# One hybrid state-space and sparse-attention block with routed expert feed-forward layer

A Trainium2 kernel in raw Bass, and a series of changes to it. Each change is traced through the code, then its result is given.

Each engine runs its own program, and the list `TOKENS` gives them one common order of projection units, state-space steps and attention steps. SP streams weights into the 12 slots of `ring`, PE multiplies them into `psum`, and ACT and DVE empty the banks and signal through `proj_free` and other semaphores. After the projections a router picks 4 of 32 experts per token, and a loop of `r * EX2` trips handles two experts per trip. In it PE forms gate and up values in banks 0 and 1, DVE and ACT apply the activation, PE multiplies by the down weights, and DVE adds the combined result to `X`. Every handoff in this loop is a semaphore count that grows with the trip index `i` or the expert index `n`.

## The inputs

The reference program's inputs, by name, type and shape:

~~~text
x: float32 [1, 256, 1024]
mix_norm_w: float32 [1, 1024]
w_in: float32 [1, 1024, 7744]
conv_w: float32 [1, 4, 2048]
conv_b: float32 [1, 2048]
dt_bias: float32 [1, 16]
a_log: float32 [1, 16]
d_skip: float32 [1, 16]
ssm_norm_w: float32 [1, 1024]
cmp_pos_k: float32 [1, 32, 64]
cmp_w1_k: float32 [1, 2048, 128]
cmp_w2_k: float32 [1, 128, 64]
cmp_pos_v: float32 [1, 32, 64]
cmp_w1_v: float32 [1, 2048, 128]
cmp_w2_v: float32 [1, 128, 64]
w_branch_ssm: float32 [1, 1024, 1024]
w_branch_nsa: float32 [1, 1024, 1024]
w_out: float32 [1, 1024, 1024]
ffn_norm_w: float32 [1, 1024]
router_w: float32 [1, 1024, 32]
router_b: float32 [1, 32]
w_gate_up: float32 [1, 32, 1024, 2048]
b_gate_up: float32 [1, 32, 2048]
w_down: float32 [1, 32, 1024, 1024]
b_down: float32 [1, 32, 1024]
final_norm_w: float32 [1024]
~~~

## The kernel

This version passes the check below. Parts that the changes do not touch are left out, as marked.

~~~python
from contextlib import ExitStack
import concourse.bass as bass
from concourse import mybir
F32 = mybir.dt.float32
I32 = mybir.dt.int32
U32 = mybir.dt.uint32
ALU = mybir.AluOpType
ACT = mybir.ActivationFunctionType
AX = mybir.AxisListType
P = 128
D = 1024
SEQ = 256
T = SEQ // P
KT = D // P
HEADS = 16
GROUPS = 4
REP = HEADS // GROUPS
DH = 64
CMP_BLOCK, CMP_STRIDE = 32, 16
NCMP = (SEQ - CMP_BLOCK) // CMP_STRIDE + 1
EXPERTS = 32
TOPK = 4
EPS = 1e-5
NEG = -1e30
CAP = 64
RING = 12
SLOT = 2048
OFF_Z, OFF_XBC, OFF_DT, OFF_Q = 0, 1024, 3072, 3088
OFF_KC, OFF_VC, OFF_KS, OFF_VS, OFF_KW, OFF_VW = 4112, 4368, 4624, 4880, 5136, 5392
OFF_NG, OFF_MG = 5648, 5696
UNITS = ([("xbc", m) for m in range(8)] + [("small", 0), ("kc", 0), ("vc", 0), ("w1k", 0), ("w1v", 0),
# ... lines 32 to 34 left out
NU = len(UNITS)
def token_order():
    u = {x: n for n, x in enumerate(UNITS)}
    out = []
    def unit(kind, m=0):
        out.append(("P", u[(kind, m)]))
    for m in range(8):
        unit("xbc", m)
        if m >= 1:
            out.append(("F", m - 1))
    unit("small")
    out += [("F", 7), ("XD", 0), ("DT", 0)]
    unit("kc")
    out += [("S1", 0)]
    unit("vc")
    out += [("XT", 0)]
    out += [("HID", 0), ("XT", 1), ("HID", 1), ("BT", 0)]
    unit("ks")
    out += [("K2", 0), ("A", 0), ("XT", 2)]
    unit("kw")
    out += [("A", 1), ("XT", 3)]
    unit("vs")
    out += [("Y", 0), ("A", 2), ("ST", 0)]
    unit("vw")
    out += [("Y", 1), ("A", 3), ("ST", 1)]
    for m in range(4):
# ... lines 61 to 64 left out
    unit("z", 1)
    out += [("Y", 7), ("V2", 0), ("CS", 0), ("GY", 0)]
    unit("z", 2)
    out += [("CP", 0), ("GY", 1), ("GN", 0)]
    unit("z", 3)
    out += [("GY", 2), ("GN", 1)]
    k = 0
    for m in range(8):
        unit("mg", m)
        if m == 0:
            out += [("GY", 3), ("GN", 2), ("SC", 0), ("GN", 3)]
        n = 2
        for _ in range(n):
            out += attn_step(k)
            k += 1
    for m in range(4):
        unit("bs", m)
# ... lines 82 to 93 left out
def attn_step(k):
    out = []
    if k + 1 < 16:
        out.append(("SC", k + 1))
    if k < 16:
        out.append(("RW", k))
    if k >= 1:
        out.append(("PV", k - 1))
    if k < 16:
        out.append(("PT", k))
    return out
TOKENS = token_order()
def hybrid_block(nc, x, mix_norm_w, w_in, conv_w, conv_b, dt_bias, a_log, d_skip, ssm_norm_w,
                 cmp_pos_k, cmp_w1_k, cmp_w2_k, cmp_pos_v, cmp_w1_v, cmp_w2_v,
                 w_branch_ssm, w_branch_nsa, w_out, ffn_norm_w, router_w, router_b,
                 w_gate_up, b_gate_up, w_down, b_down, final_norm_w, out):
    with ExitStack() as ctx:
        def sb(name, shape, dt=F32):
            return ctx.enter_context(nc.sbuf_tensor(name, shape, dt))
        def sem(name):
            return ctx.enter_context(nc.semaphore(name))
# ... lines 115 to 128 left out
        X = sb("X", [P, T, D])
        HT = sb("HT", [P, KT, SEQ])
        XC = sb("XC", [P, 16, SEQ])
        YV = sb("YV", [P, 8, SEQ])
        ZS = sb("ZS", [P, 8, SEQ])
        XDT = sb("XDT", [P, 3 * D])
        ST = sb("ST", [P, D])
        E = sb("E", [P, 2, 512])
        GM = sb("GM", [P, 2, P])
        EC = sb("EC", [P, 2, 512])
        CTE = sb("CTE", [P, 2, 512])
        TH = sb("TH", [P, 2, 512])
        QT = sb("QT", [P, 8, SEQ])
        KD = sb("KD", [P, 2, GROUPS, SEQ])
        VT = sb("VT", [P, 2, T, 256])
        PR = sb("PR", [P, P])
        PC = sb("PC", [P, P])
        PH = sb("PH", [P, 96])
        IDN = sb("IDN", [P, P])
        UPP = sb("UPP", [P, P])
        UST = sb("UST", [P, P])
        ONE = sb("ONE", [P, P])
        CM = sb("CM", [P, 256])
        CMC = sb("CMC", [P, T, 16])
        IOI = sb("IOI", [P, P], I32)
        IOT = sb("IOT", [P, P])
        EIO = sb("EIO", [P, EXPERTS])
        TH3 = sb("TH3", [P, 3])
        HM = sb("HM", [P, 8])
        W2K = sb("W2K", [P, 2, DH])
        W2V = sb("W2V", [P, DH])
        DTB = sb("DTB", [P, HEADS])
        ALG = sb("ALG", [P, HEADS])
        DCOL = sb("DCOL", [P, 8])
        RB = sb("RB", [P, EXPERTS])
        SM = sb("SM", [P, T, 64])
        DT = sb("DT", [P, 8, T, HEADS])
        ADT = sb("ADT", [P, T, HEADS])
        CS = sb("CS", [P, T, HEADS])
        DE = sb("DE", [P, HEADS])
        NG = sb("NG", [P, T, 48])
        ss = sb("ss", [P, 8])
        HID = sb("HID", [P, 2, GROUPS, 16])
        BDK = sb("BDK", [P, GROUPS, 2, 16])
        AMX = sb("AMX", [P, 2, 4, 4])
        VBD = part(ST, 0, 2, 8, DH)
        PCS = part(E, 0, T, HEADS, 16)
        PCT = part(E, 512, T, 2, P)
        BTK = part(ZS, 0, GROUPS, P)
        HIDT = part(EC, 0, 2, 5, 64)
        CST = part(GM, 0, 6, T, HEADS)
        RW_ = part(GM, 0, KT, EXPERTS)
        HVR = part(CTE, 0, 2, 2, REP, 16)
        KC2 = part(ZS, 0, GROUPS, SEQ)
        VC2 = part(ZS, 1024, GROUPS, SEQ)
        HN = part(ZS, 0, T, D)
        OT = part(ZS, 0, 8, SEQ)
        GA = part(XC, 0, T, 2048)
        SQ = EC
        SP = part(XDT, 0, 2, 2, 2, 256)
        PTS = part(XDT, 2048, 2, 512)
        MG = part(QT, 0, T, D)
        H2 = part(XC, 0, T, D)
        H2T = part(XC, 2048, KT, SEQ)
        WFF = part(YV, 0, D)
        WFN = part(YV, 1024, D)
        BGU = part(KD, 0, 2048)
        BDN = part(VT, 0, D)
        XTS = part(ZS, 0, KT, 2, CAP)
        SGA = part(ZS, 1024, 512)
        GBU = part(ZS, 1536, 512)
        LBU = part(HT, 0, 512)
        ABU = part(HT, 512, 512)
        ATS = part(HT, 1024, 4, P)
        YSB = part(HT, 1536, 512)
        CTS = part(QT, 0, 2, T, P)
        SPR = part(QT, 512, T, 2, CAP)
        CPR = part(QT, 768, T, 2, P)
        OHE = part(QT, 1280, 2, CAP)
        C2 = part(QT, 1408, 2, T, 2)
        SLT = part(QT, 1424, T, EXPERTS)
        CW = part(QT, 1488, T, EXPERTS)
        MSK = part(QT, 1552, T, EXPERTS)
        LG = part(QT, 1616, T, EXPERTS)
        MX8 = part(QT, 1680, T, 8)
        CWT = part(QT, 1712, T, P)
        OH4 = part(XDT, 0, T, TOPK, EXPERTS)
        OW4 = part(XDT, 256, T, TOPK, EXPERTS)
        RT = part(XDT, 512, 16, T, 8)
        RJ = part(XDT, 1024, T, D)
        IX8 = sb("IX8", [P, T, 8], U32)
        RCI = sb("RCI", [P, 1], I32)
        psum = ctx.enter_context(nc.psum_tensor("psum", [P, 8, 512], F32))
# ... lines 222 to 261 left out
        def slot_view(u, *dims):
            return part(ring, (u % RING) * SLOT, *dims)
        def bank(b, *dims, off=0):
            n = 1
            for d in dims:
                n *= d
            v = psum[:, b, off:off + n]
            if len(dims) == 1:
                return v
            names = "abcde"[:len(dims)]
            return v.rearrange("p (" + " ".join(names) + ") -> p " + " ".join(names),
                               **{c: d for c, d in zip(names[1:], dims[1:])})
        at_unit = {x: n for n, x in enumerate(UNITS)}
        def taken(eng, kind, m=0):
            u = at_unit[(kind, m)]
            eng.wait_ge(proj_free[bank_of[u]], freed[u] + 1)
        class Own:
            def __init__(self, eng, s):
                self.eng, self.s, self.n = eng, s, 0
            def mark(self, ins):
                self.n += 1
                ins.then_inc(self.s, 1)
            def settle(self):
                self.eng.wait_ge(self.s, self.n)
        EX2 = EXPERTS // 2
        def rounds(eng):
            eng.wait_ge(round_ready, 1)
            r = eng.value_load(RCI[0:1, 0:1], min_val=1, max_val=4)
            return r
        block = ctx.enter_context(nc.Block())
        @block.sync
        def _(sp):
            sp.dma_start(X[:], x[0].rearrange("(t p) d -> p t d", p=P)).then_inc(x_in, 16)
            def w_cols(w, c0, n):
                return w[0, :, c0:c0 + n].rearrange("(k p) n -> p k n", p=P)
# ... lines 297 to 313 left out
            def expert(e, n):
                for j in range(RING):
                    sp.wait_ge(unit_done, n * RING + (NU + j - RING + 1))
                    s = (NU + j) % RING
                    if j < 8:
                        src = w_gate_up[0, e, P * j:P * j + P, :].rearrange("(k p) n -> p k n", p=P)
                        dst = part(ring, s * SLOT, 1, 2048)
                    else:
                        src = w_down[0, e, 256 * (j - 8):256 * (j - 8) + 256, :].rearrange("(k p) n -> p k n", p=P)
                        dst = part(ring, s * SLOT, 2, 1024)
                    sp.dma_start(dst, src).then_inc(ring_full[s], 16)
            expert(0, 0)
            r = rounds(sp)
            with sp.Fori(1, r * EXPERTS) as n:
                expert(n % EXPERTS, n)
            sp.wait_ge(norm_ready, 1)
            sp.dma_start(out[0].rearrange("(t p) d -> p t d", p=P), RJ).then_inc(stored, 16)
            sp.wait_ge(stored, 16)
        @block.gpsimd
        def _(pool):
# ... lines 334 to 375 left out
            for kind, k in TOKENS:
                if kind == "XD":
                    pool.wait_ge(th_used, 4)
                    pool.wait_ge(small_in, 16 * 8)
                    for j in range(8):
                        ins = g.tensor_scalar(YV[:, j], XC[:, j], DCOL[:, j:j + 1], None, ALU.mult)
# ... lines 382 to 419 left out
        def _(pe):
            mm = nc.tensor.matmul
            def tr(o, i):
                return nc.tensor.transpose(o, i, IDN[:, :])
# ... lines 424 to 434 left out
            def unit(u):
                kind, m = UNITS[u]
                if kind == "xbc" and m == 0:
                    pe.wait_ge(ht_act, 2)
                    pe.wait_ge(ht_dve, 2)
                pe.wait_ge(ring_full[u % RING], full_at[u])
                b = bank_of[u]
                if freed[u]:
                    pe.wait_ge(proj_free[b], freed[u])
                if kind == "bs" and m == 0:
                    pe.wait_ge(yn_ready, 4)
                if kind == "bn" and m == 0:
                    pe.wait_ge(pv_read, 16)
                if kind == "wo" and m == 0:
                    pe.wait_ge(mt_ready, 4)
                src = {"bs": YV[:], "bn": OT}.get(kind, HT[:])
                if kind in ("xbc", "kc", "vc", "ks", "kw", "q", "z"):
                    w = slot_view(u, KT, 256)
                    for f in range(2):
                        for k in range(KT):
                            ins = mm(bank(b, 2, SEQ)[:, f], w[:, k, P * f:P * f + P], src[:, k, :],
                                     start=(k == 0), stop=(k == KT - 1))
                else:
                    nco = 64 if kind == "small" else 256
                    w = slot_view(u, KT, nco)
                    for t in range(T):
                        for k in range(KT):
                            ins = mm(bank(b, 2, nco)[:, t], src[:, k, P * t:P * t + P], w[:, k, :],
                                     start=(k == 0), stop=(k == KT - 1))
                ins.then_inc(unit_done, 1)
            for kind, k in TOKENS:
# ... lines 466 to 539 left out
                elif kind == "Y":
# ... lines 541 to 562 left out
                    ins.then_inc(y_full, 1)
                elif kind == "GN":
                    pe.wait_ge(sq_ready, k + 1)
                    if k == 0:
# ... lines 567 to 572 left out
                elif kind == "CS":
                    for m in range(4):
                        taken(pe, "q", m)
                    pe.wait_ge(k2_ready, 1)
                    pe.wait_ge(xdt_ready, 4)
# ... lines 578 to 589 left out
                elif kind == "SC":
                    t, j = k // 8, k % 8
                    if k == 0:
                        pe.wait_ge(gm_ready, 8)
                        pe.wait_ge(ecs_done, 4)
                        pe.wait_ge(csb_read, 8)
                        taken(pe, "ks")
                        taken(pe, "kw")
                    else:
                        pe.wait_ge(nm_ready, k)
                    nk = P * (t + 1)
                    for y in range(2):
                        for hh in range(2):
                            s = slice(64 * hh, 64 * hh + 64)
                            ins = mm(psum[:, 3 + hh, 256 * y:256 * y + nk], QT[s, j, P * t:P * t + P],
                                     KD[s, y, j // 2, 0:nk], start=True, stop=True)
                    ins.then_inc(sc_full, 1)
                elif kind == "PT":
# ... lines 608 to 621 left out
                elif kind == "PV":
                    t, j = k // 8, k % 8
                    if k == 0:
                        taken(pe, "vs")
                        taken(pe, "vw")
                        pe.wait_ge(v2_ready, 1)
                        pe.wait_ge(st_ready, 2)
# ... lines 629 to 662 left out
            for t in range(T):
                for k in range(KT):
                    ins = mm(bank(7, EXPERTS, off=EXPERTS * t), H2T[:, k, P * t:P * t + P], RW_[:, k, :],
                             start=(k == 0), stop=(k == KT - 1))
            ins.then_inc(rt_full, 1)
# ... lines 668 to 684 left out
            def gather():
                for k in range(KT):
                    for t in range(T):
                        ins = mm(bank(5 + k // 4, P, off=P * (k % 4)), H2[:, t, P * k:P * k + P],
                                 SPR[:, t].rearrange("p a b -> p (a b)"), start=(t == 0), stop=(t == T - 1))
                ins.then_inc(xte_full, 1)
            def combine(n, s):
                for t in range(T):
                    pe.wait_ge(o_read, 2 * n + t)
                    for h in range(2):
                        r = slice(64 * h, 64 * h + 64)
                        ins = mm(psum[:, 3 + h, :], CTS[r, 1 - s, t], YSB[r, :], start=True, stop=True)
                    ins.then_inc(o_full, 1)
            pe.wait_ge(prep_done, 1)
            gather()
            pe.wait_ge(zero_ready, 1)
            r = rounds(pe)
            with pe.Fori(0, r * EX2) as i:
                for s in range(2):
                    n = i * 2 + s
                    if s == 0:
                        pe.wait_ge(xte_ready, i + 1)
                        pe.wait_ge(prep_done, i + 1)
                    pe.wait_ge(gu_read, n)
                    for c in range(4):
                        mm(psum[64 * (c % 2):64 * (c % 2) + 64, c // 2, :], OHE[0:EXPERTS, s],
                           BGU[0:EXPERTS, 512 * c:512 * c + 512], start=True, stop=False)
                    for k in range(KT):
                        slot = (NU + k) % RING
                        pe.wait_ge(ring_full[slot], n * 16 + (slot_total[slot] + 16))
                        for c in range(4):
                            ins = mm(psum[64 * (c % 2):64 * (c % 2) + 64, c // 2, :], XTS[:, k, s],
                                     ring[:, slot, 512 * c:512 * c + 512], start=False, stop=(k == KT - 1))
                        ins.then_inc(unit_done, 1)
                    pe.wait_ge(at_ready, n)
                    for t in range(T):
                        ins = tr(bank(7, T, P)[:, t], CPR[:, t, s])
                    ins.then_inc(ct_full, 1)
                    pe.wait_ge(y_ready, n + 1)
                    combine(n, s)
                    pe.wait_ge(act_ready, n + 1)
                    pe.wait_ge(ct_ready, n + 1)
                    for jb in range(4):
                        ins = tr(bank(7, 4, P)[:, jb], ABU[:, P * jb:P * jb + P])
                    ins.then_inc(at_full, 1)
                    if s == 1:
                        pe.wait_ge(prep_done, i + 2)
                        gather()
                    pe.wait_ge(at_ready, n + 1)
                    for k in range(KT):
                        slot = (NU + 8 + k // 2) % RING
                        if k % 2 == 0:
                            pe.wait_ge(ring_full[slot], n * 16 + (slot_total[slot] + 16))
                        q, hf = k // 4, (k // 2) % 2
                        lhs = ATS[:, 2 * q + k % 2, 64 * hf:64 * hf + 64]
# ... lines 740 to 749 left out
        def _(act):
# ... lines 751 to 755 left out
            for w, nrow in rows:
                flat = w[0] if len(w.shape) == 2 else w[0].rearrange("a b -> (a b)")
                act.dma_start(PR[at:at + nrow, :], flat.rearrange("(a b) -> a b", b=P)).then_inc(rows_in, 16)
                at += nrow
            act.dma_start(DTB[:], dt_bias[0].partition_broadcast(P)).then_inc(small_in, 16)
            act.dma_start(ALG[:], a_log[0].partition_broadcast(P)).then_inc(small_in, 16)
            dcol = d_skip[0].rearrange("(j two) -> two j", two=2)
            for hh in range(2):
                act.dma_start(DCOL[64 * hh:64 * hh + 64, :], dcol[hh].partition_broadcast(64),
                              allow_slow_non_contiguous=True).then_inc(small_in, 16)
            act.dma_start(W2K[:, 0], cmp_w2_k[0]).then_inc(small_in, 16)
            act.dma_start(W2K[:, 1], cmp_w2_k[0]).then_inc(small_in, 16)
            act.dma_start(W2V[:], cmp_w2_v[0]).then_inc(small_in, 16)
            act.dma_start(RB[:], router_b[0].partition_broadcast(P)).then_inc(small_in, 16)
            act.wait_ge(x_in, 16)
            for t in range(T):
                a(part(YV, D * t, D), X[:, t], ACT.Square, accum_out=ss[:, t:t + 1]).then_inc(ss_ready, 1)
            act.wait_ge(dve_own, 1)
            a(ss[:, 2:4], ss[:, 0:2], ACT.Sqrt).then_inc(sq_root, 1)
            act.wait_ge(par_ready, 1)
            for b in (0, 2):
                act.wait_ge(ht_full, b + 1)
                for kk in range(2):
                    ins = a(HT[:, 2 * b + kk], bank(b, 2, SEQ)[:, kk], ACT.Copy,
                            scale=PC[:, 2 * b + kk:2 * b + kk + 1])
                ins.then_inc(ht_act, 1)
            act.wait_ge(ht_dve, 2)
            n_th = 0
            for kind, k in TOKENS:
                if kind == "P":
                    what, m = UNITS[k]
                    if what in ("w1k", "w1v", "small", "vs", "bs", "bn", "wo"):
                        continue
                    b = bank_of[k]
                    pv = bank(b, 2, SEQ)
                    act.wait_ge(unit_done, k + 1)
                    if what == "xbc":
                        for f in range(2):
                            ch = 2 * m + f
                            ins = a(XC[:, ch], pv[:, f], ACT.Identity, scale=PH[:, 16 + 48 + ch:16 + 49 + ch],
                                    bias=PH[:, ch:ch + 1])
                        ins.then_inc(hv_done, 1)
                    elif what in ("kc", "ks", "vc", "kw"):
                        if what in ("ks", "kw"):
                            y = 0 if what == "ks" else 1
                            for f in range(2):
                                for src in range(2):
                                    s = slice(64 * src, 64 * src + 64)
                                    a(KD[64 * src:64 * src + 64, y, 2 * f + src], pv[s, f], ACT.Copy)
                                    ins = a(KD[64 * (1 - src):64 * (1 - src) + 64, y, 2 * f + src], pv[s, f],
                                             ACT.Copy)
                            ins.then_inc(proj_free[b], 1)
                        else:
                            dst = KC2 if what == "kc" else VC2
                            for f in range(2):
                                for src in range(2):
                                    s = slice(64 * src, 64 * src + 64)
                                    a(dst[0:64, 2 * f + src, :], pv[s, f], ACT.Copy)
                                    ins = a(dst[64:128, 2 * f + src, 0:SEQ - 1], pv[s, f, 1:SEQ], ACT.Copy)
                            ins.then_inc(proj_free[b], 1)
                    elif what == "vw":
                        a(VT[:, 1], pv, ACT.Copy).then_inc(proj_free[b], 1)
                    elif what == "q":
                        a(QT[:, 2 * m:2 * m + 2], pv, ACT.Copy).then_inc(proj_free[b], 1)
                    elif what == "z":
                        if n_th >= 2:
                            act.wait_ge(th_used, n_th - 1)
                        a(TH[:, n_th % 2], psum[:, b], ACT.Tanh, scale=0.5).then_inc(th_ready, 1)
                        n_th += 1
                    elif what == "mg":
                        if m == 0:
                            act.wait_ge(y_full, 8)
                            act.wait_ge(cte_done, 4)
                        a(GA[:, :, 256 * m:256 * m + 256], pv, ACT.Tanh, scale=0.5).then_inc(proj_free[b], 1)
                elif kind == "F":
                    if n_th >= 2:
                        act.wait_ge(th_used, n_th - 1)
                    b = bank_of[k]
                    act.wait_ge(proj_free[b], freed[k] + 1)
                    a(TH[:, n_th % 2], XC[:, 2 * k:2 * k + 2].rearrange("p a b -> p (a b)"), ACT.Tanh
                      ).then_inc(th_ready, 1)
                    n_th += 1
                elif kind == "DT":
                    taken(act, "small")
                    own.mark(a(NG[:], SM[:, :, 16:64], ACT.Tanh, scale=0.5))
                    act.wait_ge(small_in, 16 * 8)
                    own.mark(a(ALG[:], ALG[:], ACT.Exp))
                    act.wait_ge(dt_e, 1)
# ... lines 844 to 877 left out
                elif kind == "CP":
                    act.wait_ge(cp_full, 1)
                    a(PCT[:], bank(5, T, 2, P), ACT.Copy).then_inc(cp_read, 1)
                elif kind == "SC":
                    b, nk = k % 2, P * (k // 8 + 1)
                    act.wait_ge(nm_ready, k + 1)
# ... lines 884 to 889 left out
                elif kind == "PT":
                    n = 2 * P * (k // 8 + 1)
                    act.wait_ge(pt_full, k + 1)
                    if k >= 1:
                        act.wait_ge(pv_full, k)
                    a(PTS[:, 0, 0:n], psum[:, 5, 0:n], ACT.Copy).then_inc(pt_act, 1)
                elif kind == "PV":
                    t, j = k // 8, k % 8
                    act.wait_ge(pv_full, k + 1)
                    a(OT[:, j, P * t:P * t + P], bank(7, P), ACT.Copy).then_inc(pv_read, 1)
                elif kind == "MT":
                    act.wait_ge(mt_full, k + 1)
                    a(HT[:, 2 * k:2 * k + 2].rearrange("p a b -> p (a b)"), psum[:, 3 + k % 2], ACT.Copy,
                      scale=0.5).then_inc(mt_ready, 1)
            act.wait_ge(mg_ready, 4)
            act.wait_ge(unit_done, NU - 4)
            act.dma_start(RW_, router_w[0].rearrange("(k p) e -> p k e", p=P)).then_inc(late_in, 16)
            act.dma_start(WFF, ffn_norm_w[0].partition_broadcast(P)).then_inc(late_in, 16)
            act.dma_start(WFN, final_norm_w.partition_broadcast(P)).then_inc(late_in, 16)
            act.dma_start(BGU[0:EXPERTS, :], b_gate_up[0]).then_inc(late_in, 16)
            act.dma_start(BDN[0:EXPERTS, :], b_down[0]).then_inc(late_in, 16)
            act.wait_ge(x2_ready, 4)
            for t in range(T):
                a(RJ[:, t], X[:, t], ACT.Square, accum_out=ss[:, t:t + 1]).then_inc(ss_ready, 1)
            act.wait_ge(norm_ready, 0)
            act.wait_ge(lg_ready, 1)
            a(ss[:, 2:4], ss[:, 0:2], ACT.Sqrt).then_inc(sq_root, 1)
            for b in (0, 2):
                act.wait_ge(h2t_full, b + 1)
                a(H2T[:, 2 * b:2 * b + 2].rearrange("p a b -> p (a b)"), psum[:, 3 + b], ACT.Copy
                  ).then_inc(h2t_act, 1)
            act.wait_ge(mx_ready, 1)
# ... lines 922 to 925 left out
            def tokens_in():
                for b in range(2):
                    ins = a(XTS[:, 4 * b:4 * b + 4].rearrange("p a b c -> p (a b c)"), psum[:, 5 + b], ACT.Copy)
                ins.then_inc(xte_ready, 1)
            act.wait_ge(xte_full, 1)
            tokens_in()
            act.wait_ge(zero_ready, 1)
            act.sem_inc(y_ready, 1)
            r = rounds(act)
            with act.Fori(0, r * EX2) as i:
                for s in range(2):
                    n = i * 2 + s
                    act.wait_ge(ct_full, n + 1)
                    a(CTS[:, s], bank(7, T, P), ACT.Copy).then_inc(ct_ready, 1)
                    act.wait_ge(g_ready, n + 1)
                    a(SGA, GBU, ACT.Sigmoid, scale=1.702).then_inc(sig_ready, 1)
                    act.wait_ge(at_full, n + 1)
                    a(ATS.rearrange("p a b -> p (a b)"), psum[:, 7], ACT.Copy).then_inc(at_ready, 1)
                    if s == 1:
                        act.wait_ge(xte_full, i + 2)
                        tokens_in()
                    act.wait_ge(unit_done, n * RING + (NU + RING))
                    a(YSB, psum[:, 2], ACT.Copy).then_inc(y_ready, 1)
            act.wait_ge(final_in, 1)
            for t in range(T):
# ... lines 951 to 954 left out
        def _(dve):
            own = Own(dve, dve_own)
            v = nc.vector
            def inv_rms(n, done):
                dve.wait_ge(ss_ready, 2 * n)
                done(v.tensor_scalar(ss[:, 0:2], ss[:, 0:2], 1.0 / D, EPS, ALU.mult, ALU.add))
                dve.wait_ge(sq_root, n)
                own.mark(v.reciprocal(ss[:, 4:6], ss[:, 2:4]))
                own.settle()
# ... lines 964 to 972 left out
            own.settle()
            dve.sem_inc(par_ready, 1)
            for b in (1, 3):
                dve.wait_ge(ht_full, b + 1)
# ... lines 977 to 979 left out
                ins.then_inc(ht_dve, 1)
            n_th = 0
            for kind, k in TOKENS:
                if kind == "P":
                    what, m = UNITS[k]
                    if what in ("w1k", "w1v", "kc", "vc", "ks", "kw", "vw", "q", "mg"):
                        continue
                    b = bank_of[k]
                    pv = bank(b, 2, SEQ)
                    dve.wait_ge(unit_done, k + 1)
                    if what == "xbc":
                        dve.wait_ge(hv_done, m + 1)
                        for tap in (2, 1, 0):
                            back = 3 - tap
                            for f in range(2):
                                ch = 2 * m + f
                                w = PH[:, 16 + 16 * tap + ch:17 + 16 * tap + ch]
                                o = XC[:, ch, back:SEQ]
                                ins = v.scalar_tensor_tensor(out=o, in0=pv[:, f, 0:SEQ - back], scalar=w,
                                                             in1=o, op0=ALU.mult, op1=ALU.add)
                                if not (tap == 0 and f == 1):
                                    own.mark(ins)
                                else:
                                    ins.then_inc(proj_free[b], 1)
                                if f == 1 and tap:
                                    own.settle()
                    elif what == "small":
                        v.tensor_copy(SM[:], bank(b, T, 64)).then_inc(proj_free[b], 1)
                    elif what == "vs":
                        v.tensor_copy(VT[:, 0], pv).then_inc(proj_free[b], 1)
                    elif what == "z":
                        dve.wait_ge(th_ready, n_th + 1)
                        zs = ZS[:, 2 * m:2 * m + 2].rearrange("p a b -> p (a b)")
                        own.mark(v.scalar_tensor_tensor(out=zs, in0=TH[:, n_th % 2], scalar=1.0,
                                                        in1=psum[:, b], op0=ALU.add, op1=ALU.mult))
                        own.settle()
                        dve.sem_inc(proj_free[b], 1)
                        dve.sem_inc(th_used, 1)
                        n_th += 1
                    elif what == "bs":
                        v.scalar_tensor_tensor(out=MG[:, :, 256 * m:256 * m + 256],
                                               in0=GA[:, :, 256 * m:256 * m + 256], scalar=1.0, in1=pv,
                                               op0=ALU.add, op1=ALU.mult).then_inc(proj_free[b], 1)
                    elif what == "bn":
                        ga = GA[:, :, D + 256 * m:D + 256 * m + 256]
                        v.scalar_tensor_tensor(out=ga, in0=ga, scalar=1.0, in1=pv,
                                               op0=ALU.add, op1=ALU.mult).then_inc(proj_free[b], 1)
                        dve.wait_ge(proj_free[b], freed[k] + 1)
                        mg = MG[:, :, 256 * m:256 * m + 256]
                        v.tensor_tensor(mg, mg, ga, ALU.add).then_inc(mg_ready, 1)
                    elif what == "wo":
                        xo = X[:, :, 256 * m:256 * m + 256]
                        v.tensor_tensor(xo, xo, pv, ALU.add).then_inc(x2_ready, 1)
                        dve.wait_ge(x2_ready, m + 1)
                        dve.sem_inc(proj_free[b], 1)
                elif kind == "F":
                    dve.wait_ge(th_ready, n_th + 1)
                    dve.wait_ge(proj_free[bank_of[k]], freed[k] + 1)
                    xc = XC[:, 2 * k:2 * k + 2].rearrange("p a b -> p (a b)")
                    v.scalar_tensor_tensor(out=xc, in0=TH[:, n_th % 2], scalar=1.0, in1=xc, op0=ALU.add,
                                           op1=ALU.mult).then_inc(th_used, 1)
                    n_th += 1
                elif kind == "DT":
                    taken(dve, "small")
                    dve.wait_ge(small_in, 16 * 8)
                    b16 = [P, T, HEADS]
                    own.mark(v.tensor_tensor(DT[:, 0], SM[:, :, 0:16], DTB[:].unsqueeze(1).to_broadcast(b16), ALU.add))
                    own.settle()
                    own.mark(v.tensor_scalar(DT[:, 5], DT[:, 0], -1.0, None, ALU.mult))
                    own.settle()
# ... lines 1050 to 1070 left out
                elif kind == "S1":
# ... lines 1072 to 1075 left out
                    own.settle()
                    dve.sem_inc(cs_ready, 1)
                elif kind == "XT":
                    c, half = k // 2, k % 2
# ... lines 1080 to 1280 left out
            dve.sem_inc(round_ready, 1)
            dve.sem_inc(slot_ready, 1)
            dve.wait_ge(cwt_full, 1)
            own.mark(v.tensor_copy(CWT[0:EXPERTS], bank(4, T, P)[0:EXPERTS]))
            own.settle()
            dve.sem_inc(cwt_full, 1)
            for t in range(T):
                dve.wait_ge(bd_full, t + 1)
# ... lines 1289 to 1291 left out
            def prepare(e0, settled, base):
                cols = bass.ds(e0, 2)
                def go(k, ins):
                    ins.then_inc(dve_own, 1)
                    return ins
                v.tensor_copy(C2[:, 0], SLT[:, :, cols]).then_inc(dve_own, 1)
                v.tensor_copy(C2[:, 1], CW[:, :, cols]).then_inc(dve_own, 1)
                v.tensor_copy(OHE[0:EXPERTS], IDN[0:EXPERTS, cols].unsqueeze(2)
                              .to_broadcast([EXPERTS, 2, CAP])).then_inc(dve_own, 1)
                dve.wait_ge(dve_own, base + 3)
                v.tensor_scalar(SLT[:, :, cols], SLT[:, :, cols], float(-CAP), None, ALU.add).then_inc(dve_own, 1)
                for t in range(T):
                    for s in range(2):
                        v.tensor_scalar(SPR[:, t, s], IOT[:, 0:CAP], C2[:, 0, t, s:s + 1], None, ALU.is_equal
                                        ).then_inc(dve_own, 1)
                        v.tensor_scalar(CPR[:, t, s], IOT[:], C2[:, 0, t, s:s + 1], C2[:, 1, t, s:s + 1],
                                        ALU.is_equal, ALU.mult).then_inc(dve_own, 1)
                dve.wait_ge(dve_own, base + 12)
                dve.sem_inc(prep_done, 1)
            PREP = 12
            prepare(0, None, own.n)
            base = own.n + PREP
            per = PREP + 2
            r = rounds(dve)
            with dve.Fori(0, r * EX2) as i:
                for s in range(2):
                    n = i * 2 + s
                    dve.wait_ge(unit_done, n * RING + (NU + 8))
                    gu = psum[:, 0:2, :].rearrange("p q (f two) -> p q f two", two=2)
                    v.tensor_scalar(GBU.rearrange("p (q f) -> p q f", q=2), gu[:, :, :, 0], 7.0, None, ALU.min
                                    ).then_inc(g_ready, 1)
                    v.tensor_scalar(LBU.rearrange("p (q f) -> p q f", q=2), gu[:, :, :, 1], 7.0, -7.0,
                                    ALU.min, ALU.max).then_inc(gu_read, 1)
                    dve.wait_ge(sig_ready, n + 1)
                    v.tensor_tensor(GBU, GBU, SGA, ALU.mult).then_inc(dve_own, 1)
                    dve.wait_ge(dve_own, i * per + (base + (1 if s == 0 else 2)))
                    dve.wait_ge(gu_read, n + 1)
                    v.scalar_tensor_tensor(out=ABU, in0=LBU, scalar=1.0, in1=GBU, op0=ALU.add, op1=ALU.mult
                                           ).then_inc(act_ready, 1)
                    for t in range(T):
                        dve.wait_ge(o_full, n * 2 + (t + 1))
                        xo = X[:, t].rearrange("p (a b) -> p a b", a=2)
                        v.tensor_tensor(xo, xo, psum[:, 3:5, :], ALU.add).then_inc(o_read, 1)
                    if s == 1:
                        dve.wait_ge(ct_full, n + 1)
                        prepare(((i + 1) % EX2) * 2, None, i * per + (base + 2))
            nexp = r * EXPERTS
            for t in range(T):
                dve.wait_ge(o_full, nexp * 2 + (t + 1))
                xo = X[:, t].rearrange("p (a b) -> p a b", a=2)
                v.tensor_tensor(xo, xo, psum[:, 3:5, :], ALU.add).then_inc(o_read, 1)
            dve.wait_ge(o_read, nexp * 2 + 2)
            dve.sem_inc(final_in, 1)
            dve.wait_ge(ss_ready, 6)
            v.tensor_scalar(ss[:, 0:2], ss[:, 0:2], 1.0 / D, EPS, ALU.mult, ALU.add).then_inc(lg_ready, 2)
            dve.wait_ge(sq_root, 3)
            v.reciprocal(ss[:, 4:6], ss[:, 2:4]).then_inc(lg_ready, 1)
            dve.wait_ge(lg_ready, 4)
# ... lines 1350 to 1352 left out
            dve.wait_ge(lg_ready, 6)
            dve.sem_inc(norm_ready, 1)
_INS = ['x', 'mix_norm_w', 'w_in', 'conv_w', 'conv_b', 'dt_bias', 'a_log', 'd_skip', 'ssm_norm_w',
        'cmp_pos_k', 'cmp_w1_k', 'cmp_w2_k', 'cmp_pos_v', 'cmp_w1_v', 'cmp_w2_v', 'w_branch_ssm',
        'w_branch_nsa', 'w_out', 'ffn_norm_w', 'router_w', 'router_b', 'w_gate_up', 'b_gate_up', 'w_down',
        'b_down', 'final_norm_w']
def kernel(**inputs):
# ... lines 1360 to 1365 left out
    for name in _INS:
        a = _np.ascontiguousarray(inputs[name])
        arrays[f"in_{name}_dram"] = a
        args.append(nc.dram_tensor(f"in_{name}_dram", a.shape, _mybir.dt.from_np(a.dtype), kind="ExternalInput").ap())
    args.append(nc.dram_tensor("out_0_dram", (1, 256, 1024), _mybir.dt.float32, kind="ExternalOutput").ap())
# ... lines 1371 to 1374 left out
~~~

## The check

Each version is built for the chip and then run in the instruction-level simulator with its race detector on. The run must end, and the outputs must be finite and agree with the reference within bounds. A version can fail by a data race (a PSUM bank conflict among them), a semaphore race, a deadlock, NaN or inf, wrong values, a read of memory that it has not written, or a refusal by the build. The simulator fills memory that was never written with NaN and refuses most reads of bytes that still belong to an earlier tile.

## Change 1, to the kernel above

~~~diff
--- before.py
+++ after.py
@@ -690,7 +690,7 @@
                 ins.then_inc(xte_full, 1)
             def combine(n, s):
                 for t in range(T):
-                    pe.wait_ge(o_read, 2 * n + t)
+                    pe.wait_ge(o_read, n * 2 + (t + 1))
                     for h in range(2):
                         r = slice(64 * h, 64 * h + 64)
                         ins = mm(psum[:, 3 + h, :], CTS[r, 1 - s, t], YSB[r, :], start=True, stop=True)
@@ -716,7 +716,7 @@
                             ins = mm(psum[64 * (c % 2):64 * (c % 2) + 64, c // 2, :], XTS[:, k, s],
                                      ring[:, slot, 512 * c:512 * c + 512], start=False, stop=(k == KT - 1))
                         ins.then_inc(unit_done, 1)
-                    pe.wait_ge(at_ready, n)
+                    pe.wait_ge(at_ready, n + 1)
                     for t in range(T):
                         ins = tr(bank(7, T, P)[:, t], CPR[:, t, s])
                     ins.then_inc(ct_full, 1)
@@ -730,7 +730,7 @@
                     if s == 1:
                         pe.wait_ge(prep_done, i + 2)
                         gather()
-                    pe.wait_ge(at_ready, n + 1)
+                    pe.wait_ge(at_ready, n + 2)
                     for k in range(KT):
                         slot = (NU + 8 + k // 2) % RING
                         if k % 2 == 0:
@@ -911,7 +911,6 @@
             act.wait_ge(x2_ready, 4)
             for t in range(T):
                 a(RJ[:, t], X[:, t], ACT.Square, accum_out=ss[:, t:t + 1]).then_inc(ss_ready, 1)
-            act.wait_ge(norm_ready, 0)
             act.wait_ge(lg_ready, 1)
             a(ss[:, 2:4], ss[:, 0:2], ACT.Sqrt).then_inc(sq_root, 1)
             for b in (0, 2):
@@ -931,6 +930,7 @@
             tokens_in()
             act.wait_ge(zero_ready, 1)
             act.sem_inc(y_ready, 1)
+            act.sem_inc(at_ready, 1)
             r = rounds(act)
             with act.Fori(0, r * EX2) as i:
                 for s in range(2):
@@ -1312,6 +1312,8 @@
             prepare(0, None, own.n)
             base = own.n + PREP
             per = PREP + 2
+            dve.sem_inc(gu_read, 1)
+            dve.sem_inc(o_read, 1)
             r = rounds(dve)
             with dve.Fori(0, r * EX2) as i:
                 for s in range(2):
@@ -1325,7 +1327,7 @@
                     dve.wait_ge(sig_ready, n + 1)
                     v.tensor_tensor(GBU, GBU, SGA, ALU.mult).then_inc(dve_own, 1)
                     dve.wait_ge(dve_own, i * per + (base + (1 if s == 0 else 2)))
-                    dve.wait_ge(gu_read, n + 1)
+                    dve.wait_ge(gu_read, n + 2)
                     v.scalar_tensor_tensor(out=ABU, in0=LBU, scalar=1.0, in1=GBU, op0=ALU.add, op1=ALU.mult
                                            ).then_inc(act_ready, 1)
                     for t in range(T):
@@ -1340,7 +1342,7 @@
                 dve.wait_ge(o_full, nexp * 2 + (t + 1))
                 xo = X[:, t].rearrange("p (a b) -> p a b", a=2)
                 v.tensor_tensor(xo, xo, psum[:, 3:5, :], ALU.add).then_inc(o_read, 1)
-            dve.wait_ge(o_read, nexp * 2 + 2)
+            dve.wait_ge(o_read, nexp * 2 + 3)
             dve.sem_inc(final_in, 1)
             dve.wait_ge(ss_ready, 6)
             v.tensor_scalar(ss[:, 0:2], ss[:, 0:2], 1.0 / D, EPS, ALU.mult, ALU.add).then_inc(lg_ready, 2)
~~~

The change adds one starting increment each to `at_ready`, `gu_read` and `o_read`, raises most of their waits by one, and drops the wait for `norm_ready` at 0. Two things are to be checked: whether PE overwrites `psum` banks 0 and 1 only after DVE has read them, given `pe.wait_ge(gu_read, n)`, and whether each raised wait on `o_read` and `at_ready` still names the same event.

With `dve.sem_inc(gu_read, 1)`, `gu_read` is 1 plus the finished `LBU` reads, so `pe.wait_ge(gu_read, n)` asks for only n - 1 of them and leaves expert n - 1 open. PE has passed another wait by then: during expert n - 1 it stood at `act_ready` for count n. DVE gives that increment on the `ABU` instruction, behind `dve.wait_ge(gu_read, n + 2)`, which includes that expert's own `LBU`. The `GBU` read is covered through `g_ready`, ACT's Sigmoid and `sig_ready`. The Trainium skill's page "PSUM — Partial Sum Buffer" states that increments attached to engine instructions fire on completion. Both reads of banks 0 and 1 are done before PE overwrites them.

`o_read` gets 1 plus two per expert, so `n * 2 + (t + 1)` names the same addition as before, and the end is 1 + 2·nexp + 2 = `nexp * 2 + 3`. `at_ready` gets 1 plus one `ATS` copy per expert, so `n + 1` and `n + 2` name n and n + 1 copies. All starting increments precede their engine's loop, so the first waits for 1 are met. A wait for 0 held nothing.

Verdict: it passes the check.

Result: the version passed the check.

## Change 2, on top of change 1

~~~diff
--- before.py
+++ after.py
@@ -705,7 +705,7 @@
                     if s == 0:
                         pe.wait_ge(xte_ready, i + 1)
                         pe.wait_ge(prep_done, i + 1)
-                    pe.wait_ge(gu_read, n)
+                    pe.wait_ge(gu_read, n + 1)
                     for c in range(4):
                         mm(psum[64 * (c % 2):64 * (c % 2) + 64, c // 2, :], OHE[0:EXPERTS, s],
                            BGU[0:EXPERTS, 512 * c:512 * c + 512], start=True, stop=False)
@@ -1312,8 +1312,6 @@
             prepare(0, None, own.n)
             base = own.n + PREP
             per = PREP + 2
-            dve.sem_inc(gu_read, 1)
-            dve.sem_inc(o_read, 1)
             r = rounds(dve)
             with dve.Fori(0, r * EX2) as i:
                 for s in range(2):
~~~

The change raises PE's wait on `gu_read` to `n + 1` and removes DVE's starting increments of `gu_read` and `o_read`. Two things are to be checked: whether `gu_read` can reach 1 before PE issues the first expert's matmuls, and whether `o_read` can reach the counts that `combine` and the final `nexp * 2 + 3` wait ask for.

At `n` = 0 PE asks for `gu_read` at 1. The version it starts from gave that 1 by `dve.sem_inc(gu_read, 1)`; what DVE's loop still gives is `.then_inc(gu_read, 1)` on the `LBU` read. Ahead of that read stands `dve.wait_ge(unit_done, n * RING + (NU + 8))`, here NU + 8. The projection units bring `unit_done` to NU, and the eight more come one per `k` in `range(KT)`, behind PE's own `gu_read` wait. PE waits for DVE's read, and DVE waits for PE's eight groups. ACT stands at `ct_full` for 1, which PE raises later still, and SP at n = 1, j = 0 needs 12 + NU - 11 = NU + 1. The circle is closed.

`o_read` is a second fault. `combine` asks for 1 at n = 0, t = 0, while DVE adds to it only behind `o_full`, which PE raises after that wait. The last wait asks for `nexp * 2 + 3` against 2·nexp + 2 additions. PE's program meets `gu_read` ahead of `combine`, so the first circle stops it.

Verdict: it deadlocks.

Result: the version deadlocked.

~~~text
DeadlockException: Deadlock detected!
simulate(): machine quiescent with 27 timeline(s) still parked — deadlock:
  core 0 I-2009: parked on DeviceAcquire { device: Engine { engine: PE, component: WAIT_STAGE }, role: OTHER, parts: DeviceParts { mask: 65535, mode: 0 } }
  core 0 I-2009: parked on SemWait { wait: SyncWait { sync_type: semaphore, id: 220, ant_name: Some("gu_read"), wait_mode: sem_ge_reg, wait_value: None, wait_reg: Some("PE_tmp_2006") }, receive_overhead_ns: 29 }
  core 0 I-2010: parked on DeviceAcquire { device: Engine { engine: PE, component: WAIT_STAGE }, role: OTHER, parts: DeviceParts { mask: 65535, mode: 0 } }
  core 0 I-2011: parked on DeviceAcquire { device: Engine { engine: PE, component: WAIT_STAGE }, role: OTHER, parts: DeviceParts { mask: 65535, mode: 0 } }
[cut]
~~~

## Change 3, on top of change 1

~~~diff
--- before.py
+++ after.py
@@ -705,7 +705,7 @@
                     if s == 0:
                         pe.wait_ge(xte_ready, i + 1)
                         pe.wait_ge(prep_done, i + 1)
-                    pe.wait_ge(gu_read, n)
+                    pe.wait_ge(gu_read, n + 1)
                     for c in range(4):
                         mm(psum[64 * (c % 2):64 * (c % 2) + 64, c // 2, :], OHE[0:EXPERTS, s],
                            BGU[0:EXPERTS, 512 * c:512 * c + 512], start=True, stop=False)
~~~

The change raises PE's wait on `gu_read`, ahead of each expert's bias matmuls, from `n` to `n + 1`. Two things are to be checked: whether DVE reaches its starting `gu_read` increment without needing PE to pass this wait at `n` = 0, and whether a count of `n + 1` means both `GBU` and `LBU` reads of the previous expert's `psum` banks 0 and 1 are complete.

Before its loop PE passes `pe.wait_ge(prep_done, 1)`, and that count comes from `dve.sem_inc(prep_done, 1)`, the last line of `prepare(0, None, own.n)`. On DVE the assignments to `base` and `per` issue nothing, so `dve.sem_inc(gu_read, 1)` follows with no wait between. DVE's first wait on PE's expert matmuls, `unit_done` at NU + 8, comes later, inside the loop. Whenever PE stands at `gu_read` for 1, DVE is already free to give it.

For expert n the count n + 1 is the starting 1 plus n increments, each attached to an `LBU` read, so the `LBU` read of expert n - 1 is complete. Its `GBU` read increments `g_ready`; ACT's Sigmoid waits for that and raises `sig_ready`; DVE's `ABU` instruction comes behind `sig_ready` and raises `act_ready`. PE waited for `act_ready` at n before transposing expert n - 1's `ABU`. Both reads of banks 0 and 1 therefore precede the `start=True` matmuls. The `LBU` read itself waits for the eight `unit_done` counts that PE gave in expert n - 1, and DVE's waits ahead of it rest on PE steps of earlier experts, so later trips do not stall.

Verdict: it passes the check.

Result: the version passed the check.

## Change 4, to the kernel above

~~~diff
--- before.py
+++ after.py
@@ -766,6 +766,7 @@
             act.dma_start(W2K[:, 0], cmp_w2_k[0]).then_inc(small_in, 16)
             act.dma_start(W2K[:, 1], cmp_w2_k[0]).then_inc(small_in, 16)
             act.dma_start(W2V[:], cmp_w2_v[0]).then_inc(small_in, 16)
+            act.dma_start(RW_[:], router_w[0].rearrange("(k p) e -> p k e", p=P)).then_inc(small_in, 16)
             act.dma_start(RB[:], router_b[0].partition_broadcast(P)).then_inc(small_in, 16)
             act.wait_ge(x_in, 16)
             for t in range(T):
@@ -798,13 +799,17 @@
                     elif what in ("kc", "ks", "vc", "kw"):
                         if what in ("ks", "kw"):
                             y = 0 if what == "ks" else 1
+                            if what == "ks":
+                                pass
                             for f in range(2):
                                 for src in range(2):
                                     s = slice(64 * src, 64 * src + 64)
-                                    a(KD[64 * src:64 * src + 64, y, 2 * f + src], pv[s, f], ACT.Copy)
-                                    ins = a(KD[64 * (1 - src):64 * (1 - src) + 64, y, 2 * f + src], pv[s, f],
+                                    ins = a(KD[64 * src:64 * src + 64, y, 2 * f + src], pv[s, f], ACT.Copy)
+                                    ins2 = a(KD[64 * (1 - src):64 * (1 - src) + 64, y, 2 * f + src], pv[s, f],
                                              ACT.Copy)
-                            ins.then_inc(proj_free[b], 1)
+                            ins2.then_inc(kv_act, 1)
+                            act.wait_ge(kv_act, 3 + y)
+                            act.sem_inc(proj_free[b], 1)
                         else:
                             dst = KC2 if what == "kc" else VC2
                             for f in range(2):
~~~

The change adds an early DMA of `router_w` into `RW_` counted on `small_in`, and makes `ks` and `kw` signal `kv_act`, wait on it, then increment `proj_free`. Two things are to be checked: whether `kv_act` is declared and reaches `3 + y` at each new wait, and whether `small_in` at `16 * 8` still proves its readers' buffers landed, with `RW_` in `GM` conflicting with no user.

In the `ks` branch `y` is 0: ACT adds 1 to `kv_act` and then waits for 3, and `kw` stands behind that wait. The `kc` and `vc` branch ends in `ins.then_inc(proj_free[b], 1)` and adds nothing to `kv_act`. On the counts of these branches 1 stands against 3, a fault unless a line left out adds the missing 2. It would be met second: `("XD", 0)` and `("DT", 0)`, with their waits on `small_in`, come ahead of `unit("ks")`.

`small_in` had eight DMAs: `DTB`, `ALG`, two halves of `DCOL`, two of `W2K`, `W2V` and `RB`, which is `16 * 8` = 128. `RW_` is a ninth, so the total is 144, while Pool still waits for 128. The Trainium skill's page "DMA: Bandwidth & Descriptors" states that completion is not FIFO per issuing engine. Thus `RW_` and seven others can meet the wait while a half of `DCOL` is in flight, and Pool reads `DCOL[:, j:j + 1]` unordered. Nor does 128 show that `RW_`, 8·32 = 256 elements filling `GM`, has landed. The count no longer names one set of transfers.

Verdict: it fails with a semaphore race.

Result: the version failed with a semaphore race.

~~~text
SemaphoreRace: Pool (I-322) waits for semaphore $118 small_in >= 128, which can be met by Activation (I-2245) (incremented it to 16), Activation (I-2246) (incremented it to 32), Activation (I-2247) (incremented it to 48), Activation (I-2248) (incremented it to 64), Activation (I-2249) (incremented it to 80), Activation (I-2250) (incremented it to 96), Activation (I-2251) (incremented it to 112), Activation (I-2252) (incremented it to 128) and also by Activation (I-2246) (incremented it to 32), Activation (I-2247) (incremented it to 48), Activation (I-2248) (incremented it to 64), Activation (I-2249) (incremented it to 80), Activation (I-2250) (incremented it to 96), Activation (I-2251) (incremented it to 112), Activation (I-2252) (incremented it to 128), Activation (I-2253) (incremented it to 144): on hardware the wait may pass after either.
~~~
